# A change to a kernel

A Trainium2 kernel in Tile. Each change is traced through the code before it is run; then its result is given, and at the end why.

## The inputs

From the reference program:

~~~python
D_MODEL = 1024
BATCH = 1
SEQ = 1024
DEPTH = 2
CTX_LEN = 256
GRID_W = 64
MIX_W = D_MODEL
FOURIER_W = MIX_W // 4
FOURIER_GROUPS = 4
FOURIER_GD = FOURIER_W // FOURIER_GROUPS
POOL_W = MIX_W // 4
POOL_WINDOWS = (2, 4, 8, 16)
POOL_GD = POOL_W // len(POOL_WINDOWS)
ATTN_W = MIX_W - FOURIER_W - POOL_W
QK_DIM = 64
V_DIM = 2 * QK_DIM
N_HEADS = ATTN_W // V_DIM
QK_W = N_HEADS * 2 * QK_DIM
Q_BLOCK = 128
ROPE_THETA = 10000.0
EPS = 1e-6
A_OFF = 0
B_OFF = A_OFF + FOURIER_W
Q_OFF = B_OFF + POOL_W
K_OFF = Q_OFF + QK_W
V_OFF = K_OFF + QK_W
G_OFF = V_OFF + ATTN_W
IN_W = G_OFF + MIX_W
DEPTH_2 = 1
CHUNK = 64
SUB = 16
N_SUB = CHUNK // SUB
A_HEADS = 8
A_DK = 128
A_KEY = A_HEADS * A_DK
A_DV = D_MODEL // A_HEADS
B_HEADS = 4
B_KEY = D_MODEL // 2
B_DK = B_KEY // B_HEADS
B_DV = D_MODEL // B_HEADS
B_RANK = 16
B_GATE_NORM = 16.0
C_HEADS = 8
C_DK = 128
C_KEY = C_HEADS * C_DK
C_DV = D_MODEL // C_HEADS
C_CONV = 4
C_QKV = 2 * C_KEY + D_MODEL
D_FF = 4 * D_MODEL
def setup_inputs(seed=0):
    out = dict(first_inputs(seed))
    for name, value in second_inputs(seed + 1).items():
        if name != "x":
            out[name + "_2"] = value
    return out
def setup_inputs(seed=0):
    import zlib
    import numpy as np
    out = dict(_drawn_inputs(seed))
    spreads = {}
    factors = {'qk_norm_g': 8.0, 'lam_vecs': 2.81, 'subln_g': 3.789}
    for name, (base, spread) in spreads.items():
        noise = np.random.default_rng([zlib.crc32(name.encode()), seed]).standard_normal(out[name].shape)
        drawn = base * np.exp(spread * noise) if base else spread * noise
        out[name] = jnp.asarray(drawn.astype(out[name].dtype))
    for name, factor in factors.items():
        out[name] = (out[name] * factor).astype(out[name].dtype)
    return out
~~~

## The kernel

This version passes the check below. Parts that the changes do not touch are left out, as marked.

~~~python
import math
from contextlib import ExitStack, nullcontext
import numpy as np
import concourse.bass as bass
import concourse.tile as tile
from concourse import mybir
F32 = mybir.dt.float32
F32R = mybir.dt.float32r
I32 = mybir.dt.int32
AF = mybir.ActivationFunctionType
ALU = mybir.AluOpType
AX = mybir.AxisListType
ADD, SUB, MUL, MAX, MIN = ALU.add, ALU.subtract, ALU.mult, ALU.max, ALU.min
D = 1024
KT = 8
TX = 1024
TC = 256
T = TX + TC
NTT = T // 128
SEG = ((0, 512), (512, 512), (1024, 256))
# ... lines 21 to 32 stand in the diff
def shape_tables():
    t = {}
    t["ident"] = np.eye(128, dtype=np.float32)
    rows = TX // 64
    row = np.repeat(np.arange(rows), 64).astype(np.float32)
    col = np.tile(np.arange(64), rows).astype(np.float32)
    inv = (np.float32(10000.0) ** (-np.arange(0, 32, 2, dtype=np.float32) / np.float32(32))).astype(np.float32)
    ar, ac = row[:, None] * inv[None], col[:, None] * inv[None]
    ang = np.concatenate([ar, ar, ac, ac], axis=-1).astype(np.float64)
    cos, sin = np.cos(ang).T, np.sin(ang).T
    sign = np.where(np.arange(64) % 32 < 16, -1.0, 1.0)[:, None]
    rope = np.stack([np.tile(cos, (2, 1)), np.tile(sin * sign, (2, 1))], 1)
    t["rope"] = np.ascontiguousarray(rope.astype(np.float32))
    for n, L in (("dft_x", TX), ("dft_c", TC)):
        i = np.arange(L // 2)
        a = 2 * np.pi * ((i[:, None] * i[None]) % L) / L
        t[n] = (np.stack([np.cos(a), np.sin(a)]) / np.sqrt(L)).astype(np.float32)
    i = np.arange(64)
    a = 2 * np.pi * ((i[:, None] * i[None]) % 64) / 64
    z = np.zeros((2, 128, 128))
    for g in range(2):
        z[0, g * 64:g * 64 + 64, g * 64:g * 64 + 64] = np.cos(a) / 8
        z[1, g * 64:g * 64 + 64, g * 64:g * 64 + 64] = -np.sin(a) / 8
    t["dft_ch"] = z.astype(np.float32)
    inv_w = np.zeros((128, 2))
    edge = np.ones((128, 2, 16))
    for tl in range(2):
        for g in range(2):
            w = (2, 4, 8, 16)[tl * 2 + g]
            lo, hi = w // 2, w - w // 2 - 1
            p = slice(g * 64, g * 64 + 64)
            inv_w[p, tl] = 1.0 / w
            for j in range(lo):
                edge[p, tl, j] = w / (j + hi + 1)
            for j in range(16 - hi, 16):
                edge[p, tl, j] = w / (16 - j + lo)
    t["pool_t"] = np.concatenate([inv_w, edge.reshape(128, 32)], 1).astype(np.float32)
    j, i = np.arange(128)[:, None], np.arange(128)[None]
    t["tri"] = np.stack([j <= i, j + 0 * i >= 0], 1).astype(np.float32)
    t["dmin"] = np.where(i >= j, 0.0, -1e30).astype(np.float32)
    i, j = np.arange(32)[:, None], np.arange(32)[None]
    lv = [i == j] + [(i // m == j // m + 1) & (j // m % 2 == 0) for m in (1, 2, 4, 8, 16)]
    t["lvmask"] = np.tile(np.stack([m.T for m in lv], 1), (4, 1, 1)).astype(np.float32)
    ind = np.zeros((128, 14))
    ind[:, 10] = ind[:, 13] = 1
    ind[:64, 0] = 1 / 64
    ind[64:, 1] = 1 / 64
    ind[:, 2:4] = 1
    ind[:, 4] = -0.5
    for n, L in enumerate((TX, TC)):
        ind[:, 6 + 2 * n] = 1 / np.sqrt(L)
        ind[:, 7 + 2 * n] = -1 / np.sqrt(L)
    t["ind"] = ind.astype(np.float32)
    return t
ORDER = "E0 O S1 T0 H0 M1 XP XT PA XH XO T1 DV S0 W E1 H1 PB M0 k T2 H2 R Q L2 PC k XR k"
LAG = 3
SOON, EARLY = 600, 2
AHEAD, NAHEAD = 100, 2
LATE = dict(w4=("yt", "ym", "mix", "xn"), w2=("sssq", "ssacc", "ntt", "xts"))
SMALL = ("nms", "nrs", "ntmp")
FIRST = 4
AFT = 5
CTX = 1, 5
NA, N2 = 1, 3
class Tiles:
    def __init__(self, tiles):
        self.tiles = tiles
    def __getitem__(self, i):
        t = self.tiles[i[1]]
        return t[i[0], i[2]] if len(i) > 2 else t
class Model:
    def __init__(self, tc, a, out, ctx, dbg=None, stop=None):
        self.tc, self.nc, self.a, self.out, self.ctx = tc, tc.nc, a, out, ctx
        self.dbg = dbg or (lambda *x: None)
        self.stop = stop
        self.turns = {}
        self.late = []
    def grid(self, name, shape, *counts):
        if not counts:
            return self.dr.tile(shape, F32, name=name)
# ... lines 113 to 162 left out
        mm(ps, a[0], b[0], start=first, stop=False)
        mm(ps, a[0], b[1], start=False, stop=False)
        mm(ps, a[1], b[0], start=False, stop=last)
# ... lines 166 to 176 left out
    def proceed(self, stages=None):
# ... lines 178 to 182 left out
        if stages:
            self.late.append(stages)
# ... lines 185 to 330 left out
    def load_x(self, x, g, ss, sp, tp):
        nc, a = self.nc, self.a
        off, ln = SEG[g]
        for t in range(ln // 128):
# ... lines 335 to 347 left out
            nc.scalar.activation(out=sq, in_=st, func=AF.Square, accum_out=ss[:, i:i + 1])
# ... lines 349 to 353 left out
        V = nc.vector
# ... lines 355 to 386 left out
        V.tensor_tensor(out=m, in0=pt, in1=b.unsqueeze(2).to_broadcast([128, 4, 2]), op=ADD)
# ... lines 388 to 395 left out
    def rms_bcast(self, xk, ln):
        nc, sp = self.nc, self.np_
        acc = sp.tile([128, 512], F32, tag="ssacc", name="ssacc", bufs=1)[:, :ln]
        for k in range(8):
            if k == 0:
                nc.scalar.activation(out=acc, in_=xk[0], func=AF.Square)
                continue
            sq = sp.tile([128, 512], F32, tag="sssq", name="sssq", bufs=2)[:, :ln]
            nc.scalar.activation(out=sq, in_=xk[k], func=AF.Square)
            nc.vector.tensor_tensor(out=acc, in0=acc, in1=sq, op=ADD)
        nt = ln // 128
        ps = self.npp.tile([128, 4, 2], F32, tag="st", name="st", bufs=1)
# ... lines 408 to 419 left out
        self.nc.tensor.matmul(ps, col.to_broadcast([128, 128]), self.ident, start=True, stop=True)
    def norm_mod(self, l, xk, g, rs=None):
# ... lines 422 to 426 left out
        for k in range(8):
# ... lines 428 to 430 left out
            if rs is not None and k % 2:
                nc.scalar.activation(out=tt, in_=tt, func=AF.Identity, bias=shift)
                acts.append(nc.scalar.activation(out=h[0][:, k], in_=tt, func=AF.Copy))
# ... lines 434 to 447 left out
    def layer(self, l):
# ... lines 449 to 461 left out
        def more(n=1):
            for _ in range(n):
                while open_:
                    next(open_.pop(), 0)
                if left:
                    with self.tc.issue_after(self.mark.ins):
                        open_.append(self.mod_stages(*left.pop(0), mw, tp, 5, True, "fo", 5))
                        next(open_[0])
        with ExitStack() as es:
# ... lines 471 to 522 left out
            for t in range(NTT):
                v.append(vp.tile([128, 512], F32, tag=f"v_f{t}", name="v_f"))
# ... lines 525 to 562 left out
    def load_y(self, yp, y_d, g, ks, n=8, m=3, sp=None):
# ... lines 564 to 566 left out
        for k in ks:
# ... lines 568 to 573 left out
            hi.append(yh)
            lo.append(yl)
        return hi, lo
    def qk_evac(self, l, kind, head, g, ps, qk_d, rope, sp, late, tp):
        nc = self.nc
        V = nc.vector
# ... lines 580 to 587 left out
        nc.scalar.activation(out=sq, in_=ps, func=AF.Square)
# ... lines 589 to 601 left out
        V.tensor_scalar(out=ms, in0=stp[:, :nt].rearrange("p t m -> p m t"), scalar1=EPS, scalar2=None, op0=ADD)
# ... lines 603 to 617 left out
        V.tensor_tensor(out=w, in0=st, in1=bc, op=MUL)
# ... lines 619 to 632 left out
    def attention(self, l, es, ak, ps_s, qk_d, v, g_d, y_d, upd):
        nc = self.nc
        V, G, mm = nc.vector, nc.gpsimd, nc.tensor.matmul
# ... lines 636 to 641 left out
        def prep(hd):
# ... lines 643 to 645 left out
            for m in range(2):
# ... lines 647 to 649 left out
                todo.append((t[:, 0:2], qk_d[hd][m][0:2].rearrange("i u d t -> (u d) i t")))
                todo.append((t[:, 2, :TQ], qk_d[hd][m][2, :, :, :TQ].rearrange("u d t -> (u d) t")))
# ... lines 652 to 700 left out
        def turn_h(t, i):
            if t and i < len(t.grp):
                n = t.grp[i]
                if t.qt % 2 == 0:
                    t.parts.append(self.ring(sp, [128, n, 256], F32, f"p_f{n}", 4 if n == 4 else 2))
# ... lines 706 to 721 left out
        for hd in range(4):
            for qt in range(8):
                steps.append(tile_of(hd, qt, steps[-1].parts if qt % 2 else []))
# ... lines 725 to 742 left out
        def step(i):
# ... lines 744 to 753 left out
            def ocopy():
                if done:
# ... lines 756 to 760 left out
                    if done.qt in (3, 7):
                        ends.append([i, key, done.qt])
# ... lines 763 to 768 left out
            def turn_hx():
                t = cx[2]
                if t:
                    if t.qt == 8:
                        t.parts.append(sp.tile([128, 2, 256], F32, tag="p_x", name="p_x", bufs=1))
# ... lines 774 to 780 left out
            def ocopy_x():
                if cp:
# ... lines 783 to 785 left out
                    ends.append([i + 6 - CTX[1], key, 9])
# ... lines 787 to 809 left out
            def square():
                for e, j, a in each():
                    if j == 0:
                        e.append(self.norm_square(*a, g_d))
# ... lines 814 to 830 left out
    def norm_square(self, hd, t0, n, oT, sp, g_d):
# ... lines 832 to 836 left out
        nc.scalar.activation(out=sq[:, :ln], in_=oT[:, :ln], func=AF.Square)
# ... lines 838 to 843 left out
        V = self.nc.vector
# ... lines 845 to 849 left out
        V.scalar_tensor_tensor(out=ms, in0=ps[:, 2, 0:2 * n:2], scalar=1.0 / 128, in1=tmp, op0=MUL, op1=ADD)
# ... lines 851 to 864 left out
        V, G = nc.vector, nc.gpsimd
# ... lines 866 to 984 left out
    def home(self, tag):
        if tag == "y":
            return self.hp
        return self.mp if tag in {RING.get(n, home) for home, names in LATE.items() for n in names} else self.mq
    def wt(self, name, shape=None, dt=F32):
        tag = RING.get(name, "w4")
        return self.home(tag).tile(shape or [128, TX], dt, tag=tag, name=name, bufs=BUFS[tag])
    def wh(self, name, shape=None, dt=F32):
        tag = RING.get(name, "w2")
# ... lines 994 to 996 left out
    def mixer(self, es):
# ... lines 998 to 1017 left out
        end = 1 + max(i for i, n in enumerate(MIX_LAST.split()) if n not in LAST)
        for p, order in zip(range(4), (MIX, MIX, MIX, MIX_LAST)):
# ... lines 1020 to 1068 left out
    def m_n(self, p):
# ... lines 1070 to 1075 left out
        sm = self.wt("sm")[0:32]
# ... lines 1077 to 1084 left out
        z, e = ([self.wt(n) for _ in range(4)] for n in ("bz", "be"))
# ... lines 1086 to 1105 left out
    def gates(self, p, g0, br, f):
# ... lines 1107 to 1111 left out
        for tt in range(4):
# ... lines 1113 to 1118 left out
            sg = self.wh("gs", [128, 2, 256])
# ... lines 1120 to 1131 left out
    def out_norm(self, o, p, f0, br, eps, dv):
        nc = self.nc
        V = nc.vector
# ... lines 1135 to 1137 left out
        if new:
            for i in range(n):
                h["y"][f0 + i] = self.wt(f"y{f0 + i}", [128, 8, 128])
        for cs in (slice(0, 4), slice(4, 8)) if p == 3 and br == 2 else (slice(0, 8),):
            nt = cs.stop - cs.start
            gt = []
            for i in range(n):
                t = self.wt("gt", [128, 8, 128])[:, cs] if nt == 8 else self.wh("gth", [128, 4, 128])
                nc.sync.dma_start(out=t, in_=self.g2_d[br][2 * p + f0 + i][:, cs])
                gt.append(t)
            ss = [self.st("on_ss", [128, 8])[:, :nt] for _ in o]
            ms, rs, tmp = (self.st(f"on_{k}", [128, 8])[:, :nt] for k in ("ms", "rs", "tmp"))
            for i, ot in enumerate(o):
                for c in range(nt):
                    junk = self.st("on_j", [128, 128], bufs=2)
                    nc.scalar.activation(out=junk, in_=ot[:, cs.start + c], func=AF.Square, accum_out=ss[i][:, c:c + 1])
# ... lines 1154 to 1169 left out
    def m_Y(self, p, f):
# ... lines 1171 to 1173 left out
        for g in range(2):
# ... lines 1175 to 1179 left out
            else:
                t = self.wt("yt", [128, 2, 512], F32R)
# ... lines 1182 to 1190 left out
    def m_Aq(self, p):
        nc = self.nc
        q = self.heads[p]["aq"] = [self.wt("aq") for _ in range(2)]
# ... lines 1194 to 1204 left out
    def m_Af(self, p):
        nc = self.nc
        f_, k = self.heads[p]["af"], self.heads[p]["ak"] = [[self.wt(n) for _ in range(2)] for n in ("af", "ak")]
# ... lines 1208 to 1215 left out
    def m_Av(self, p):
# ... lines 1217 to 1220 left out
        v = self.heads[p]["av"] = [self.wt("v0", [128, 8, 128]) for _ in range(2)]
# ... lines 1222 to 1227 left out
    def m_Bk(self, p):
        qk = self.heads[p]["bqk"] = [self.wt("bq"), self.wt("bk")]
# ... lines 1230 to 1234 left out
    def m_GB(self, p):
        h = self.heads[p]
        z = self.wt("bz")
# ... lines 1238 to 1240 left out
    def values(self, cols, v=None, segs=(0, 1)):
        v = v or [self.wt("v", [128, 8, 128]) for _ in range(2)]
# ... lines 1243 to 1247 left out
    def gla(self, q_, P_, k_, v, o):
        nc = self.nc
        V, G, mm = nc.vector, nc.gpsimd, nc.tensor.matmul
        ndv = len(v)
        o += [self.wt("o", [128, 8, 128]) for _ in range(ndv)]
# ... lines 1253 to 1344 left out
        V = nc.vector
        ps = self.tpp.tile([128, 8, 32], F32, tag="tp", name="dsp")
# ... lines 1347 to 1352 left out
        V.tensor_tensor(out=x, in0=ps[:, :, 16:24], in1=ab[:, 1].unsqueeze(1).to_broadcast([128, 8, 8]), op=ADD)
# ... lines 1354 to 1356 left out
        V.scalar_tensor_tensor(out=x, in0=x, scalar=0.0, in1=e, op0=MAX, op1=ADD)
        ea = mp.tile([128, 8], F32, name="ds_ea")
        nc.scalar.activation(out=ea, in_=ab[:, 0], func=AF.Exp)
        V.scalar_tensor_tensor(out=x, in0=x, scalar=-1.0, in1=ea.unsqueeze(1).to_broadcast([128, 8, 8]), op0=MUL, op1=MUL)
# ... lines 1361 to 1364 left out
        V.tensor_copy(out=bb, in_=ps2)
        self.bcum = bb[:, 0].rearrange("p (a b) -> p a b", b=8)
        kd = mp.tile([128, 64], F32, name="ds_kd")
        V.tensor_tensor(out=kd, in0=bb[:, 1], in1=bb[:, 0], op=SUB)
# ... lines 1369 to 1377 left out
        V.tensor_copy(out=two[:, 0], in_=self.bcum.rearrange("p c h -> p h c"))
        V.tensor_scalar(out=two[:, 1], in0=self.eb.rearrange("p c h -> p h c"), scalar1=-1.0, scalar2=None, op0=MUL)
# ... lines 1380 to 1382 left out
        V.tensor_copy(out=rows, in_=tp)
        self.dec_d = self.dr.tile([2, 8, TX], F32, name="dec_d")
        nc.sync.dma_start(out=self.dec_d.rearrange("j h (c t) -> (j h c) t", t=128), in_=rows)
    def conv(self, p, part):
        nc, V = self.nc, self.nc.vector
        out = [self.wt("cvo") for _ in range(2)]
# ... lines 1389 to 1407 left out
    def sumsq_tokens(self, t, nm):
        nc = self.nc
        ps = self.tpp.tile([128, 8, 2], F32, tag="tp", name=nm)
        for g in range(2):
            sq = self.wh("sqt")
            nc.scalar.activation(out=sq, in_=t[:, 512 * g:512 * g + 512], func=AF.Square)
# ... lines 1414 to 1428 left out
    def m_CP(self, p, f):
        nc = self.nc
        V, G, mm = nc.vector, nc.gpsimd, nc.tensor.matmul
# ... lines 1432 to 1434 left out
        d = self.wt("D", [128, 8, 128])
# ... lines 1436 to 1441 left out
        kd = self.wt("kd", [128, 8, 128])
# ... lines 1443 to 1449 left out
        for c in range(8):
            junk = self.st("on_j", [128, 128], bufs=2)
            nc.scalar.activation(out=junk, in_=kd[:, c], func=AF.Square, accum_out=ms[:, c:c + 1])
        V.tensor_scalar(out=ms, in0=ms, scalar1=EPS, scalar2=None, op0=ADD)
        bR, nk = (h[n][f] for n in ("bR", "nk"))
        V.reciprocal(out=bR, in_=ms)
        V.tensor_tensor(out=bR, in0=bR, in1=self.beta[:, :, hd], op=MUL)
        G.tensor_tensor(out=kd, in0=kd, in1=self.kds[:, :, hd:hd + 1].to_broadcast([128, 8, 128]), op=MUL)
        m_ = self.wt("Mt", [128, 8, 128])
# ... lines 1459 to 1470 left out
        V.tensor_tensor(out=nk, in0=ms, in1=rs, op=MUL)
        h["Mt"][f], h["D"][f], h["KD"][f] = m_, d, kd
    def m_I(self, p):
        nc = self.nc
        V, G = nc.vector, nc.gpsimd
        md, ud = self.heads[p]["md"], self.heads[p]["ud"]
        mr = self.wt("mr", [128, 32, 32])
# ... lines 1478 to 1493 left out
    def m_U(self, p, f):
        nc = self.nc
        V, G, mm = nc.vector, nc.gpsimd, nc.tensor.matmul
        h = self.heads[p]
        ud, Mt = h["ud"], h["Mt"][f]
        u = self.wt("U", [128, 8, 128])
# ... lines 1500 to 1521 left out
        V.tensor_scalar(out=t[32:64, :, 0:32], in0=tp[32:64], scalar1=-1.0, scalar2=None, op0=MUL)
        for b in (0, 2):
            V.tensor_scalar(out=u[32 * b:32 * b + 32, :, 32 * b + 32:32 * b + 64], in0=up[32 * b:32 * b + 32], scalar1=-1.0, scalar2=None, op0=MUL)
        yp = self.lvp.tile([128, 8, 64], F32, tag="lv", name="yp64")
        for c in range(8):
            mm(yp[64:128, c], Mt[0:64, c, 64:128], t[0:64, c], start=True, stop=True, tile_position=(0, 64))
        V.tensor_copy(out=yb[64:128], in_=yp[64:128])
        up = self.lvp.tile([128, 8, 64], F32, tag="lv", name="up64")
        for c in range(8):
            mm(up[0:64, c], yb[64:128, c], u[64:128, c, 64:128], start=True, stop=True, tile_position=(64, 0))
        V.tensor_scalar(out=u[0:64, :, 64:128], in0=up[0:64], scalar1=-1.0, scalar2=None, op0=MUL)
        h["U"][f] = u
    def m_CQ(self, p, f):
        nc = self.nc
        V, mm = nc.vector, nc.tensor.matmul
        h = self.heads[p]
        kT, vT, qT, D = (h[n] for n in ("kT", "vT", "qT", "D"))
        hd = 2 * p + f
        v = h["cv"][f] = self.wt("cvt", [128, 8, 128])
        for g in range(2):
            tp = self.tpp.tile([128, 4, 128], F32, tag="tp", name="vtp")
            for j in range(4):
                c = 4 * g + j
                nc.tensor.transpose(tp[:, j], vT[f][:, c * 128:(c + 1) * 128], self.ident)
            cs = slice(4 * g, 4 * g + 4)
            V.tensor_tensor(out=v[:, cs], in0=tp, in1=h["nk"][f][:, cs].unsqueeze(2).to_broadcast([128, 4, 128]), op=MUL)
        ps = self.sumsq_tokens(qT[f], "qss")
        ep = self.st("c_eps", [128, 8], bufs=4)
        V.tensor_scalar(out=ep, in0=ps[:, :, 0], scalar1=EPS, scalar2=EPS * 128, op0=ADD, op1=MUL)
        h["eps"][f] = ep
        PT = D[f]
        qd = h["qd"][f] = self.wt("qd")
        nc.sync.dma_start(out=qd, in_=self.dec_d[1, hd].partition_broadcast(128))
        for g in range(2):
            cs = slice(4 * g, 4 * g + 4)
            qk = self.lvp.tile([128, 4, 128], F32, tag="lv", name="qk")
            for j in range(4):
                c = 4 * g + j
                s = slice(c * 128, c * 128 + 128)
                mm(qk[:, j], kT[f][:, s], qT[f][:, s], start=True, stop=True)
            V.tensor_tensor(out=PT[:, cs], in0=qk, in1=D[f][:, cs], op=MUL)
            s = slice(512 * g, 512 * g + 512)
            nc.gpsimd.tensor_tensor(out=qd[:, s], in0=qT[f][:, s], in1=qd[:, s], op=MUL)
    def m_D(self, p, f):
        nc = self.nc
        V, mm = nc.vector, nc.tensor.matmul
        h = self.heads[p]
        hd = 2 * p + f
        kT, KD, U, PT, qd, v = (h[n][f] for n in ("kT", "KD", "U", "D", "qd", "cv"))
        o = h["oC"][f] = self.wt("co", [128, 8, 128])
        st = None
        for c in range(8):
            cs = slice(c * 128, c * 128 + 128)
            if c % 4 == 0:
                ops = self.op_.tile([128, 4, 128], F32, tag="o", name="cops")
            if c:
                rp = self.spp.tile([128, 128], F32, tag="s", name="rp")
                mm(rp, kT[:, cs], st, start=True, stop=True)
                r = self.st("c_r", [128, 128], bufs=3)
                V.scalar_tensor_tensor(out=r, in0=rp, scalar=self.eb[:, c, hd:hd + 1], in1=v[:, c], op0=MUL, op1=ADD)
            else:
                r = v[:, c]
            xp = self.spp.tile([128, 128], F32, tag="s", name="xp")
            mm(xp, U[:, c], r, start=True, stop=True)
            vn = self.st("c_vn", [128, 128], bufs=3)
            V.tensor_scalar(out=vn, in0=xp, scalar1=h["bR"][f][:, c:c + 1], scalar2=None, op0=MUL)
            dst = ops[:, c % 4]
            if c:
                mm(dst, qd[:, cs], st, start=True, stop=False)
            mm(dst, PT[:, c], vn, start=c == 0, stop=True)
            if c % 4 == 3:
                nc.scalar.activation(out=o[:, c - 3:c + 1], in_=ops, func=AF.Copy)
            if c < 7:
                sp = self.spp.tile([128, 128], F32, tag="s", name="csp")
                mm(sp, KD[:, c], vn, start=True, stop=True)
                new = self.st("c_st", [128, 128], bufs=3)
                if c == 0:
                    V.tensor_scalar(out=new, in0=sp, scalar1=-1.0, scalar2=None, op0=MUL)
                else:
                    V.scalar_tensor_tensor(out=new, in0=st, scalar=self.al[:, c, hd:hd + 1], in1=sp, op0=MUL, op1=SUB)
                st = new
            if c % 4 == 3:
# ... lines 1604 to 1617 stand in the diff
        y = [Tiles(o["y"][j] + [self.heads[3]["yt"][f, g][j] for f in range(2)]) for j in range(2)]
        for wb in range(4):
            t = self.wt("mix", [128, 2, 512])
            o["mix"] += [t[:, 0], t[:, 1]]
            def evac(f, g, ps):
                self.nc.vector.tensor_copy(out=t[:, f], in_=ps)
            self.proj_fm([self.a["w_out_2"][0][:, 256 * wb:256 * wb + 256]], {g: y}, (g,), evac)
            yield
    def o_N(self, g):
        nc, V = self.nc, self.nc.vector
        off, ln = SEG[g]
        mix = self.mo[g]["mix"]
        bp = self.rms_bcast(mix, ln)
        x2 = self.mo[g]["x2"] = []
        for k in range(8):
            if k % 2 == 0:
                t = self.wt("xn", [128, 2, 512])
                nc.scalar.dma_start(out=t, in_=self.x_d[2][:, k:k + 2, off:off + ln])
            x = t[:, k % 2]
            V.scalar_tensor_tensor(out=mix[k], in0=mix[k], scalar=self.vec["ln_mix_post_2"][:, k:k + 1], in1=bp, op0=MUL, op1=MUL)
            nc.gpsimd.tensor_tensor(out=x, in0=x, in1=mix[k], op=ADD)
            self.dbg(f"xm_{k}_{g}", x)
            x2.append(x)
        self.new_h(g)
        self.norm_gain(x2, self.vec["ln_mlp_pre_2"], g)
    def o_X(self, g):
        nc = self.nc
        off, x2 = SEG[g][0], self.mo[g]["x2"]
        for t in range(4):
            for q in range(2):
                ps = self.tpp.tile([128, 4, 128], F32, tag="tp", name="xtp")
                for j in range(4):
                    nc.tensor.transpose(ps[:, j], x2[4 * q + j][:, t * 128:(t + 1) * 128], self.ident)
                st = self.wh("xts")
                nc.scalar.activation(out=st, in_=ps.rearrange("p a b -> p (a b)"), func=AF.Copy)
                nc.scalar.dma_start(out=self.x2_t[off // 128 + t][:, 512 * q:512 * q + 512], in_=st)
    def mlp(self):
        nc, a = self.nc, self.a
        V = nc.vector
        with ExitStack() as es:
            self.pp = self.pool("pp", bufs=4, space=PSUM, ctx=es)
            gp = self.pool("hid", ctx=es)
            ap = self.pool("dnp", space=PSUM, ctx=es)
            fp = self.fp
            for th in range(2):
                for fh in range(2):
                    hid = []
                    for wb in range(8):
# ... lines 1666 to 1672 stand in the diff
                            V.tensor_tensor(out=hl, in0=r, in1=hh.bitcast(F32), op=SUB)
                            hid.append((hh, hl))
                        c0 = 2048 * fh + 256 * wb
                        with self.tc.high_priority(offset=AHEAD) if th + fh == 0 and wb < NAHEAD else nullcontext():
                            self.proj_fm([a["w_up_2"][0][:, c0:c0 + 256]], self.h, (th,), evac_u)
                    if fh == 0:
                        acc = [gp.tile([128, D], F32, tag=f"acc{t}", name=f"acc{t}", bufs=1) for t in range(4)]
                        ss = gp.tile([128, 4, 2], F32, tag="ss", name="ss", bufs=2)
                    if th + fh == 0:
                        lnp = gp.tile([128, D], F32, name="lnp")
                        nc.scalar.dma_start(out=lnp, in_=a["ln_mlp_post_2"][0].partition_broadcast(128))
                    for ob in range(2):
                        os_ = slice(512 * ob, 512 * ob + 512)
                        ps = [ap.tile([128, 512], F32, tag=f"dn{t}", name=f"dn{t}", bufs=1) for t in range(4)]
                        for kk in range(16):
                            r0 = 2048 * fh + 128 * kk
                            w = self.split_wide(a["w_down_2"][0][r0:r0 + 128, os_])
                            for t in range(4):
                                ts = slice(128 * t, 128 * t + 128)
                                self.mm3(ps[t], (hid[kk][0][:, ts], hid[kk][1][:, ts]), w, kk == 0, kk == 15)
                        for t in range(4):
                            d = acc[t][:, os_]
                            if fh == 0:
                                V.tensor_copy(out=d, in_=ps[t])
                                continue
                            V.tensor_tensor(out=d, in0=d, in1=ps[t], op=ADD)
                            sq = gp.tile([128, 512], F32, tag="fsq", name="fsq", bufs=2)
                            nc.scalar.activation(out=sq, in_=d, func=AF.Square, accum_out=ss[:, t, ob:ob + 1])
                            nc.gpsimd.tensor_tensor(out=d, in0=d, in1=lnp[:, os_], op=MUL)
                ms, rs, tmp = (gp.tile([128, 4], F32, tag=f"f{n}", name=f"f{n}", bufs=2) for n in ("ms", "rs", "tmp"))
                V.tensor_reduce(out=ms, in_=ss, axis=AX.X, op=ADD)
                V.tensor_scalar(out=ms, in0=ms, scalar1=1.0 / D, scalar2=EPS, op0=MUL, op1=ADD)
                self.rsqrt(rs, ms, tmp)
                for t in range(4):
                    row = 512 * th + 128 * t
                    xt = (self.wt("y0") if t % 2 else gp.tile([128, D], F32, tag="fx", name="fx", bufs=2))
                    nc.sync.dma_start(out=xt, in_=self.x2_t[row // 128])
                    V.scalar_tensor_tensor(out=xt, in0=acc[t], scalar=rs[:, t:t + 1], in1=xt, op0=MUL, op1=ADD)
                    nc.sync.dma_start(out=self.out[0, row:row + 128], in_=xt)
        self.h_es.close()
_INS = [
    "x", "c", "ctx", "c_ctx", "norm_g", "w_mod", "b_mod", "w_in", "w_fourier", "w_pool", "pool_scale", "qk_norm_g",
    "lam_vecs", "subln_g", "w_out", "ln_mix_pre_2", "ln_mix_post_2", "ln_mlp_pre_2", "ln_mlp_post_2", "w_in_2",
    "hgrn_lb_logits_2", "gla_w_gk_2", "gla_b_gk_2", "gdn_conv_2", "gdn_a_log_2", "gdn_dt_bias_2",
    "hgrn_onorm_2", "gla_onorm_2", "gdn_onorm_2", "w_out_2", "w_up_2", "w_down_2",
]
_OUTS = [((1, 1024, 1024), "float32")]
def kernel(**inputs):
    import concourse.bacc as _bacc
    from concourse.bass_utils import run_bass_kernel_spmd as _run
    nc = _bacc.Bacc("TRN2", target_bir_lowering=False, num_devices=1)
    arrays, args = {}, {}
    given = {name: inputs[name] for name in _INS}
    given.update(shape_tables())
    for name, value in given.items():
        v = np.ascontiguousarray(value)
        arrays[f"in_{name}_dram"] = v
        args[name] = nc.dram_tensor(f"in_{name}_dram", v.shape, mybir.dt.from_np(v.dtype), kind="ExternalInput").ap()
    shape, dtype = _OUTS[0]
    out = nc.dram_tensor("out_0_dram", shape, mybir.dt.from_np(np.dtype(dtype)), kind="ExternalOutput").ap()
    with tile.TileContext(nc, schedule_with_timeline_sim=True) as tc, ExitStack() as ctx:
        Model(tc, args, out, ctx).build()
    r = _run(nc, [arrays], core_ids=[0])
    return r.results[0]["out_0_dram"]
~~~

## The check

Each version is built for the chip and then run in the instruction-level simulator with its race detector on. The run must end, and the outputs must be finite and agree with the reference within bounds. A version can fail by a data race, a semaphore race, a deadlock, NaN or inf, wrong values, a read of memory that it has not written, or a refusal by the build. The simulator fills memory that was never written with NaN and refuses most reads of bytes that still belong to an earlier tile. Tile gives a tile its slot at its first write; tiles of one tag take their slots in the order in which the code first writes them, while other ready work may be reordered; a deadlock over slots is found when the kernel is built.

## Change 1, to the kernel above

~~~diff
--- before.py
+++ after.py
@@ -21,12 +21,12 @@
 EPS = 1e-6
 HILO, RAW = 6, 4
 BUFS = dict(w4=16, w2=8, y=2, gs=2, sqt=1)
-MIX = ("Aq Af GA0 GA0 gA0 gA1 n Bk GA1 GA1 NA0 NA1 Bv GB gB0 GB gB1 Ck CP0 CP1 NB Cv I Cq U0 gA0+ CQ0 D0 D0 "
-        "U1 CQ1 D1 gC1 D1 gA1+ gC0 NC0 NC1 Y0 Y0 Y1 Av+ Y1")
+MIX = ("Aq Af GA0 gA0 GA0 Bk GA1 gA1 GA1 n NA0 NA1 Bv GB gB0 GB gB1 Ck CP0 CP1 Cv I Cq NB U0 gC0 CQ0 D0 D0 U1 CQ1 D1 "
+       "gC1 D1 Av+ Aq+ NC0 NC1 Y0 Y0 Y1 Y1")
 MIX_FIRST = "Av Aq Av Aq"
 MIX_LAST = ("Af Aq Av GA0 GA0 Bk GA1 NA0 GA1 Bv NA1 GB GB Ck CP0 CP1 Cv I gB1 Cq U0 U1 CQ0 D0 D0 CQ1 gB0 gC0 D1 "
-        "gC1 NB NC1 NC0 D1 L0 Y0 Y1 P0 NC0 NC1 P0 Y0 P0 P0 Y1 N0 X0 L1 P1 P1 P1 P1 N1 X1")
-RING = {"y0": "y", "y1": "y", "v0": "y", "gs": "gs", "sqt": "sqt"}
+        "gC1 NB NC1 NC0 D1 L0 Y0 Y1 P0 NC0 NC1 P0 Y0 P0 P0 Y1 L1 N0 X0 P1 P1 P1 P1 N1 X1")
+RING = {"y0": "y", "y1": "y", "v0": "y", "ye": "y", "gs": "gs", "sqt": "sqt"}
 LAST = "L0 L1 P0 P1 N0 N1 X0 X1".split()
 PSUM = bass.MemoryType.PSUM
 ENGINES = {mybir.EngineType.PE, mybir.EngineType.Activation, mybir.EngineType.DVE, mybir.EngineType.Pool}
@@ -1604,14 +1604,12 @@
                 yield
     def o_L(self, g):
         off, ln = SEG[g]
-        y = []
-        for j in range(2):
-            ts = []
-            for k in range(0, 6, 2):
-                t = self.wt("ym", [128, 2, 512], F32R)
+        y = [[], []]
+        for k in range(0, 6, 2):
+            for j in range(2):
+                t = self.wt("ye" if g and k == 0 else "ym", [128, 2, 512], F32R)
                 self.nc.gpsimd.dma_start(out=t, in_=self.y2_d[j][k // 2][:, :, off:off + ln])
-                ts += [t[:, 0], t[:, 1]]
-            y.append(ts)
+                y[j] += [t[:, 0], t[:, 1]]
         self.mo[g] = dict(y=y, mix=[])
     def o_P(self, g):
         o = self.mo[g]
@@ -1666,7 +1664,7 @@
                         def evac_u(f, g, ps):
                             r = fp.tile([128, 512], F32, tag="mr", name="mr", bufs=3)
                             nc.scalar.activation(out=r, in_=ps, func=AF.Relu)
-                            V.tensor_tensor(out=r, in0=r, in1=ps, op=MUL)
+                            nc.scalar.activation(out=r, in_=r, func=AF.Square)
                             i = len(hid)
                             hh, hl = ((fp if i < FIRST else gp).tile([128, 512], F32R, tag=f"{n}{i}", name=n, bufs=1) for n in ("hid_hi", "hid_lo"))
                             nc.scalar.activation(out=hh, in_=r, func=AF.Copy)
~~~

### Trace

1. The hunks, in diff order.
 - `MIX`: `GA0`/`gA0`/`GA1`/`gA1` are interleaved differently. `n`, `NB` and `gC0` move. `gA0+` and `gA1+` vanish. `Av+` moves ahead of `NC0 NC1 Y0 Y0 Y1 Y1`, and an `Aq+` follows it. This touches tags `y` (2 slots) and `w4` (16), the projection PSUM, and DRAM `g2_d`.
 - `MIX_LAST`: `L1` moves from after `X0` to before `N0`.
 - `RING`: `"ye": "y"` is added.
 - `o_L`: the loops over `j` and `k` are exchanged, and for `g=1, k=0` the tile is `ye` in tag `y`.
 - `evac_u`: the VectorE product becomes an in-place ScalarE Square.

2. `evac_u` first. Before: `r = relu(ps)`, then `r*ps`. For ps = 3 this gives 9, for ps = -3 it gives 0. After: `relu(ps)` squared, again 9 and 0. `r` is an SBUF F32 tile, legal as ScalarE input and output. The same tile is used in place by `V.tensor_tensor(out=r, in0=r ...)` before, so its three-slot `mr` ring is not lengthened. Tile records the read-after-write between the two activations and waits on it. The later `hh` copy and `hl` subtraction still read `r`. PSUM `ps` is released earlier, after the Relu. Values agree within fp32 rounding and the table's small budget for Square, so this place closes.

3. `o_L` values. Does the loop exchange mix up hi and lo? For k=0, j=0 and then j=1 are loaded from `self.y2_d[j][0]`. k=2 uses index 1 and k=4 index 2. Each `y[j]` receives six views in k order, and `self.mo[g]` stores `y=y`. The old form built the same two lists. The line `y[j] += [t[:, 0], t[:, 1]]` settles it.

4. `ye` size and slots. `[128, 2, 512]` F32R is 4096 bytes per partition, equal to `[128, TX]` F32 and to `[128, 8, 128]`. `home("y")` returns `self.hp`, so the pool exists and the tag does not grow. With g=1 two `ye` tiles are needed, j=0 and j=1, and `BUFS` gives `y=2`. Their predecessors are p=3's `y0` and `y1`, last read by the `Y` stages. In the new `MIX_LAST`, `L1` stands after the last `Y1`, so no later-written reader of y0/y1 is needed. The `ye` tiles are read by `P1`, and the MLP's `self.wt("y0")` comes after them. No cycle is seen there.

5. `L1` before `N0` in `w4`. `L1` now takes four `ym` tiles (k = 2 and 4, two j each). `N0` then takes four `xn` tiles. L0's six `ym` are last read by the fourth `P0`, which stands before `L1`. Four `mix` tiles of g=0 and the `yt` tiles for g=1 stay alive. 4 mix + 4 ym + 4 xn is 12. The number of live `yt` tiles rests on `m_Y`, whose lines are left out. At up to four this fits 16. `N0` frees `mix` in its loop and needs only `xn`. Nothing printed shows a cycle.

6. Now the main `MIX`, on tag `y`. Users of its two slots are `v0` in `m_Av` (`self.heads[p]["av"] = [self.wt("v0", ...) for _ in range(2)]`) and `y0`, `y1` in `out_norm` (`h["y"][f0 + i] = self.wt(f"y{f0 + i}", ...)`). For p=0: `v0` a and b are written by `Av`. GA0 and GA1 read them, NA0 and NA1 then write y0 and y1 into those slots, and NB, NC0 and NC1 work on them. The Y stages read them out. So y0 and y1 live until the final Y0 and Y1.

7. Where does `Av+` sit? In the old order it is `Y0 Y0 Y1 Av+ Y1`. If `Av+` writes `v0` for a later p too, the first takes y0's slot, free by then. The second would then wait for y1's slot, which only the last `Y1` must free. Only that one stage stands behind it.
 In the new order `Av+` comes before NC0, NC1 and all four Y. If `Av+` writes `v0` for a later p too, the first write of either `v0` must wait for y0 or y1, whose remaining accessors are all written later. Is that fatal? Not alone, since other ready work may be scheduled past a blocked write. It is fatal if NC0, NC1 or Y need something standing behind the blocked write.

8. What does NC0 need? `out_norm` takes `self.wt("gt", [128, 8, 128])` for br=2 when p<3. `gt` is not in `RING` as printed, so its tag is `w4`. Tiles of one tag are first written in code order. `Aq+` stands in front and takes `[self.wt("aq") for _ in range(2)]`, also `w4`. So `gt` of NC0 cannot be first written until both `aq` tiles are.

9. What does the first write of `aq` need? It is the evacuation of a projection out of PSUM. That projection follows Av+'s projection. If they go to `v0`, Av+'s results cannot leave PSUM while `v0` has no slot. For 1024 tokens `v0` needs eight 128-token outputs, or four for one segment. If both stages draw on one PSUM tag with a handful of banks, Av+'s results fill it and Aq+'s matmuls never get a bank.
 The chain is then: `v0` waits for Y0; Y0 waits for NC0's y; NC0 waits for `gt`; `gt` waits for `aq`; `aq` waits for PSUM held by Av+'s results; these wait for `v0`. That is a closed cycle. The PSUM tag of both projections stands in left-out lines, but PSUM has eight banks in all, and `tp`, `lv`, `o` and `s` already take part of them, so separate rings for the two are improbable.

10. Does `Aq+` also strain `w4` itself? The two new `aq` tiles live from p's end into p+1's GA stages. NC0 adds a `gt` and NC1 another. `U`, `D`, `KD`, `qd`, `cv` are finished once D1 is done. That leaves room, so 16 slots alone do not block.

11. `gA0+` and `gA1+` are removed. `MIX_LAST` holds no `gA0` or `gA1`, yet has `NA0 NA1`, which load `self.g2_d[br][2 * p + f0 + i]`. Who writes branch A's gates for p=3? In the old text only p=2's `gA0+`/`gA1+` name them. In the new text no token does. Whether `mixer` finishes or supplies them is in left-out lines, as is the body of `gates`, and `MIX_LAST` also lacks `n`, so absence alone does not settle it. If nothing supplies them, the DRAM read meets unwritten bytes in simulation, after the build.

12. The remaining moves. `gC0` now precedes CQ0 and still precedes NC0. `NB` moves behind `Cq`, after GB and both gB tokens. `n` still precedes `GB`. `gA0` and `gA1` still precede NA0 and NA1. All dependencies stay forward.

13. Weighing. The `Av+ Aq+` placement ahead of NC and Y likely makes the `y` ring and the `w4` ring wait on each other through PSUM, and this would be met at the build. The missing p=3 A gates would be met only later, in simulation. Both lean on omitted lines, the first less so. The forecast is a slot deadlock found at the build.

Verdict before the run: it deadlocks (chance of passing: 30 in 100).

### Result

The version produced NaN or inf.

~~~text
NonfiniteError: g2_d_0_6_14433 has 131072 nan elements, 100%
~~~

## Trying a fix

Step 11 names this gap. `g2_d_0_6` is branch 0, index `2 * p + f0` = 6, so p=3 and f=0; its 131072 NaN are 128*8*128 elements, all of it. Giving `MIX_LAST` its own `gA0` and `gA1` ahead of `NA0` leaves the new `MIX` untouched.

~~~diff
--- before.py
+++ after.py
@@ -25,5 +25,5 @@
        "gC1 D1 Av+ Aq+ NC0 NC1 Y0 Y0 Y1 Y1")
 MIX_FIRST = "Av Aq Av Aq"
-MIX_LAST = ("Af Aq Av GA0 GA0 Bk GA1 NA0 GA1 Bv NA1 GB GB Ck CP0 CP1 Cv I gB1 Cq U0 U1 CQ0 D0 D0 CQ1 gB0 gC0 D1 "
+MIX_LAST = ("Af Aq Av GA0 gA0 GA0 Bk GA1 gA1 NA0 GA1 Bv NA1 GB GB Ck CP0 CP1 Cv I gB1 Cq U0 U1 CQ0 D0 D0 CQ1 gB0 gC0 D1 "
         "gC1 NB NC1 NC0 D1 L0 Y0 Y1 P0 NC0 NC1 P0 Y0 P0 P0 Y1 L1 N0 X0 P1 P1 P1 P1 N1 X1")
 RING = {"y0": "y", "y1": "y", "v0": "y", "ye": "y", "gs": "gs", "sqt": "sqt"}
~~~

Both branch A gates of p=3 are now written before `NA0` and `NA1` load them, and Tile orders the DRAM read after the write. One token per gate already serves p=0 in `MIX`. The gate tile has its own `gs` ring of two slots, so `w4` and `y` gain no tile. Risks are the omitted token handling in `mixer` and a shifted projection order that could expose a slot deadlock; both look small. Chance of passing: 85 in 100.

The patched version passed the check.

The run confirms that with `gA0` and `gA1` in `MIX_LAST` the p=3 load reads written data, and that no slot deadlock or other fault shows; the patched version was not run on a chip. The patch cures the fault and gives up no part of the change. The two tokens were added in one patch, so neither is tested alone. How `mixer` reads the tokens and which tiles `gates` takes besides `gs` stand partly in left-out lines, so the try's claim that `w4` and `y` gain no tile is not shown by the printed code. Restoring `gA0+` and `gA1+` in `MIX` would be another place, not run here.

## Why change 1 failed

The rule comes from the message together with the code: a DRAM tile must be written before it is read, and the simulator fills unwritten memory with NaN. Before the change `gA0+` and `gA1+` in `MIX`, likely acting at p=2 for the next p, supplied what `NA0` and `NA1` of `MIX_LAST` load. By the code the second head of p=3, index 7, lost its writer as well.

On a chip the same load would fetch whatever the DRAM held, and the gated output would be wrong; this is not run, but follows from the code.

The trace in hindsight. Step 9 went wrong. It built a cycle from "`v0` waits for Y0" through `aq` and PSUM, although `Av+` acts for a later p and `m_Av` writes `v0` only for p=0. Step 13 then ranked this cycle above the missing gates and forecast a deadlock at the build; the version was built and failed in simulation. The patched version keeps `Av+ Aq+` ahead of `NC0 NC1 Y0 Y0 Y1 Y1` and passes, so that placement is no fault.

Step 11 found the real place, "In the new text no token does", and left it open because `MIX_LAST` also lacks `n`. That comparison was not followed up: `n` has no + form in the old `MIX` either, whereas the gates had `gA0+` and `gA1+` there, and exactly these were removed.

Step 12's "All dependencies stay forward" held only within `MIX` and passed over the last pass, where `NA0` had no producer.

To carry over. When a software-pipelined order string loses a prefetch stage such as `gA0+`, check for every pass, the last one with its own string included, that some stage of that pass or of an earlier one still writes each DRAM tile before the pass reads it.
